# Closing stage of the kernel: where the second token tile's final sums live in PSUM, and how the scalar, vector and tensor engines take turns on those banks

A Trainium2 kernel in raw Bass, reviewed for correctness before it was run.

## The reference

~~~python
import jax, jax.numpy as jnp
from jax import lax
import numpy as np
D_MODEL = 2048
BATCH = 1
SEQ = 256
DEPTH = 2
CHUNK = 64
EPS = 1e-6
A_BLOCK = 128
A_GROUPS = 4
A_WIDTH = D_MODEL // 2
A_GROUP_DIM = A_WIDTH // A_GROUPS
B_WINDOWS = (2, 4, 8, 16)
B_GROUPS = len(B_WINDOWS)
B_WIDTH = D_MODEL // 2
B_GROUP_DIM = B_WIDTH // B_GROUPS
EVEN_IN = 2 * A_WIDTH + B_WIDTH
EVEN_MIX = A_WIDTH + B_WIDTH
C_HEADS = 16
C_HEAD_DIM = 128
C_WIDTH = C_HEADS * C_HEAD_DIM
Q_BLOCK = 128
ODD_IN = 3 * C_WIDTH + C_HEADS
D_FF = 5632
CONV_WIDTH = 3
N_EVEN = (DEPTH + 1) // 2
N_ODD = DEPTH // 2
kernel_name = 'hybrid_gmlp_pool_fox_encoder'
def rms_norm(x, g):
    x32 = x.astype(jnp.float32)
    y = x32 * lax.rsqrt(jnp.mean(x32 * x32, axis=-1, keepdims=True) + EPS)
    return (y * g.astype(jnp.float32)).astype(x.dtype)
def group_layer_norm(v, g, b):
    v32 = v.astype(jnp.float32)
    mu = jnp.mean(v32, axis=-1, keepdims=True)
    var = jnp.mean(jnp.square(v32 - mu), axis=-1, keepdims=True)
    y = (v32 - mu) * lax.rsqrt(var + EPS) * g.astype(jnp.float32) + b.astype(jnp.float32)
    return y.astype(v.dtype)
def block_causal_mask(n):
    c = jnp.arange(n) // CHUNK
    return c[:, None] >= c[None, :]
def spatial_gating(z, ln_g, ln_b, w_s, b_s):
    bsz, s, _ = z.shape
    u = z[..., :A_WIDTH]
    v = z[..., A_WIDTH:].reshape(bsz, s, A_GROUPS, A_GROUP_DIM)
    v = group_layer_norm(v, ln_g, ln_b)
    v = v.reshape(bsz, s // A_BLOCK, A_BLOCK, A_GROUPS, A_GROUP_DIM)
    w = jnp.where(block_causal_mask(A_BLOCK)[None], w_s, jnp.zeros((), w_s.dtype))
    gate = jnp.einsum('gts,bnsgd->bntgd', w, v) + b_s.T[None, None, :, :, None]
    return u * gate.reshape(bsz, s, A_WIDTH)
def multiscale_pool(p, w_pool, scale):
    bsz, s, _ = p.shape
    p = p.reshape(bsz, s, B_GROUPS, B_GROUP_DIM)
    pos = jnp.arange(s)
    outs = []
    for j, w in enumerate(B_WINDOWS):
        xg = p[:, :, j, :]
        x32 = xg.astype(jnp.float32)
        cs = jnp.cumsum(x32, axis=1)
        lagged = jnp.pad(cs, ((0, 0), (w, 0), (0, 0)))[:, :s]
        count = jnp.minimum(pos + 1, w).astype(jnp.float32)[None, :, None]
        d = ((cs - lagged) / count - x32).astype(p.dtype)
        outs.append(d @ w_pool[j])
    return jnp.concatenate(outs, axis=-1) * scale
def forgetting_attention(q, k, v, log_f):
    bsz, s, h, dh = q.shape
    c = jnp.cumsum(log_f, axis=1).transpose(0, 2, 1)
    scale = dh ** -0.5
    outs = []
    for i in range(s // Q_BLOCK):
        q0 = i * Q_BLOCK
        kl = q0 + Q_BLOCK
        logits = jnp.einsum('bqhd,bkhd->bhqk', q[:, q0:kl], k[:, :kl]).astype(jnp.float32) * scale
        logits = logits + c[:, :, q0:kl, None] - c[:, :, None, :kl]
        causal = (q0 + jnp.arange(Q_BLOCK))[:, None] >= jnp.arange(kl)[None, :]
        logits = jnp.where(causal, logits, -jnp.inf)
        probs = jax.nn.softmax(logits, axis=-1).astype(v.dtype)
        outs.append(jnp.einsum('bhqk,bkhd->bqhd', probs, v[:, :kl]))
    return jnp.concatenate(outs, axis=1)
def conv_ffn(h, w_up, conv_w, conv_b, w_down):
    s = h.shape[1]
    up = h @ w_up
    padded = jnp.pad(up, ((0, 0), (CONV_WIDTH - 1, 0), (0, 0)))
    conv = conv_b
    for j in range(CONV_WIDTH):
        conv = conv + padded[:, j:j + s] * conv_w[j]
    gate, val = conv[..., :D_FF], conv[..., D_FF:]
    return (jax.nn.silu(gate) * val) @ w_down
def setup_inputs(seed: int = 0) -> dict:
    key = jax.random.key(seed)
    ks = jax.random.split(key, 20)
    f32 = jnp.float32
    def nrm(k, shape, scale):
        return jax.random.normal(k, shape, f32) * scale
    return {
        'x': nrm(ks[0], (BATCH, SEQ, D_MODEL), 1.0),
        'norm_mix_g': 1.0 + nrm(ks[1], (DEPTH, D_MODEL), 0.05),
        'norm_ffn_g': 1.0 + nrm(ks[2], (DEPTH, D_MODEL), 0.05),
        'final_norm_g': 1.0 + nrm(ks[3], (D_MODEL,), 0.05),
        'w_in_even': nrm(ks[4], (N_EVEN, D_MODEL, EVEN_IN), D_MODEL ** -0.5),
        'ln_v_g': 1.0 + nrm(ks[5], (N_EVEN, A_GROUPS, A_GROUP_DIM), 0.05),
        'ln_v_b': nrm(ks[6], (N_EVEN, A_GROUPS, A_GROUP_DIM), 0.02),
        'w_spatial': nrm(ks[7], (N_EVEN, A_GROUPS, A_BLOCK, A_BLOCK), A_BLOCK ** -0.5),
        'b_spatial': 1.0 + nrm(ks[8], (N_EVEN, A_GROUPS, A_BLOCK), 0.1),
        'w_pool': nrm(ks[9], (N_EVEN, B_GROUPS, B_GROUP_DIM, B_GROUP_DIM), B_GROUP_DIM ** -0.5),
        'pool_scale': 1.0 + nrm(ks[10], (N_EVEN, B_WIDTH), 0.1),
        'w_out_even': nrm(ks[11], (N_EVEN, EVEN_MIX, D_MODEL), EVEN_MIX ** -0.5),
        'w_in_odd': nrm(ks[12], (N_ODD, D_MODEL, ODD_IN), D_MODEL ** -0.5),
        'b_forget': jax.random.uniform(ks[13], (N_ODD, C_HEADS), f32, 1.0, 5.0),
        'w_out_odd': nrm(ks[14], (N_ODD, C_WIDTH, D_MODEL), C_WIDTH ** -0.5),
        'w_up': nrm(ks[15], (DEPTH, D_MODEL, 2 * D_FF), D_MODEL ** -0.5),
        'conv_w': nrm(ks[16], (DEPTH, CONV_WIDTH, 2 * D_FF), CONV_WIDTH ** -0.5),
        'conv_b': nrm(ks[17], (DEPTH, 2 * D_FF), 0.02),
        'w_down': nrm(ks[18], (DEPTH, D_FF, D_MODEL), D_FF ** -0.5),
    }
def reference(x, norm_mix_g, norm_ffn_g, final_norm_g, w_in_even, ln_v_g, ln_v_b,
              w_spatial, b_spatial, w_pool, pool_scale, w_out_even, w_in_odd,
              b_forget, w_out_odd, w_up, conv_w, conv_b, w_down):
    bsz, s, _ = x.shape
    for i in range(DEPTH):
        h = rms_norm(x, norm_mix_g[i])
        if i % 2 == 0:
            e = i // 2
            p = h @ w_in_even[e]
            z = jax.nn.gelu(p[..., :2 * A_WIDTH], approximate=False)
            y_a = spatial_gating(z, ln_v_g[e], ln_v_b[e], w_spatial[e], b_spatial[e])
            y_b = multiscale_pool(p[..., 2 * A_WIDTH:], w_pool[e], pool_scale[e])
            mix = jnp.concatenate([y_a, y_b], axis=-1) @ w_out_even[e]
        else:
            o = i // 2
            p = h @ w_in_odd[o]
            q = p[..., :C_WIDTH].reshape(bsz, s, C_HEADS, C_HEAD_DIM)
            k = p[..., C_WIDTH:2 * C_WIDTH].reshape(bsz, s, C_HEADS, C_HEAD_DIM)
            v = p[..., 2 * C_WIDTH:3 * C_WIDTH].reshape(bsz, s, C_HEADS, C_HEAD_DIM)
            f_logit = (p[..., 3 * C_WIDTH:] + b_forget[o]).astype(jnp.float32)
            log_f = jax.nn.log_sigmoid(f_logit)
            att = forgetting_attention(q, k, v, log_f).reshape(bsz, s, C_WIDTH)
            mix = att @ w_out_odd[o]
        x = x + mix
        x = x + conv_ffn(rms_norm(x, norm_ffn_g[i]), w_up[i], conv_w[i], conv_b[i], w_down[i])
    return rms_norm(x, final_norm_g)
_drawn_inputs = setup_inputs
def setup_inputs(seed=0):
    import zlib
    import numpy as np
    out = dict(_drawn_inputs(seed))
    spreads = {}
    factors = {'ln_v_g': 3.074, 'ln_v_b': 7.312, 'conv_b': 3.409}
    for name, (base, spread) in spreads.items():
        noise = np.random.default_rng([zlib.crc32(name.encode()), seed]).standard_normal(out[name].shape)
        drawn = base * np.exp(spread * noise) if base else spread * noise
        out[name] = __import__('jax').numpy.asarray(drawn.astype(out[name].dtype))
    for name, factor in factors.items():
        out[name] = (out[name] * factor).astype(out[name].dtype)
    return out
~~~

## The kernel before

This version failed with a data race:

~~~text
PsumBankConflict: PSUM bank conflict (core 0): Activation READ(ps_turned) and the earlier DVE READ(ps_turned) both use PSUM bank 0, partitions 0-31, and nothing orders them: the earlier instruction is DVE instruction #2031 and engine Activation is only synchronized with DVE instructions through #2030. Two engines may not access one 2048-byte PSUM bank within the same 32-partition quadrant at the same time, reads included and whether or not their bytes overlap (here partitions 0-127 on DVE and 0-127 on Activation): the bank is one single-ported RAM per partition and the hardware does not arbitrate. On trn2 the NEFF runs to completion and NRT reports TRAINIUM_NC_ERROR_TYPE_PSUM_COLLISION (NRT_EXEC_COMPLETED_WITH_ERR, code 1004), a colliding read can return corrupted data and a colliding Activation or DVE write is mostly dropped; measured for every pairing of a PE write, an Activation read or write and a DVE read or write in one block, clean across quadrants and across banks. Order the two with a semaphore wait, or put them on different banks. (neuron-cc's scheduler fences such pairs, in a pass concourse does not run; Tile serializes the accesses to each PSUM bank.)
Prior Instruction I-4900 : DVE TensorTensor wait:S[last_sums_done]>=5 out=[dt.float32@w_raw_set+2048:[[8192, 128], [1, 512]]] in=[dt.float32@ps_turned_set:[[2048, 128], [1, 512]], dt.float32@work_set:[[5760, 128], [1, 512]]] op=AluOpType.mult  update:S[second_token_tile_times_gain]++1
[cut]
~~~

Parts that the change does not touch are left out, as marked.

~~~python
from contextlib import ExitStack
import concourse.bass as bass
from concourse import mybir
ALU = mybir.AluOpType
ACT = mybir.ActivationFunctionType
F32 = mybir.dt.float32
F32R = mybir.dt.float32r
AX_X = mybir.AxisListType.X
P = 128
RING = 4
LEAD = 3
PIECE = 2048
KC = 16
TOK = 256
EPS = 1e-6
MASKED = -3.0e38
def at(const, step=0, r=0):
    return const if isinstance(r, int) and r == 0 else r * step + const
def value(eng, expr):
    return expr if isinstance(expr, int) else eng.snap(expr)
def build(nc, x_in, norm_mix_g, norm_ffn_g, final_norm_g, w_in_even, ln_v_g, ln_v_b, w_spatial,
          b_spatial, w_pool, pool_scale, w_out_even, w_in_odd, b_forget, w_out_odd, w_up, conv_w,
          conv_b, w_down, out, c_dram):
    D = x_in.shape[2]
    FF = w_down.shape[1]
    HEADS = b_forget.shape[1]
    FT = FF // P
    GROUP = 4
    NG = FT // GROUP
    AW = D // 2
    AG = ln_v_g.shape[1]
    GD = AW // AG
    assert (D, FF, GD, HEADS) == (2048, 5632, 256, 16) and x_in.shape[1] == TOK
    N_V0 = 0
    N_POOL = 8
    N_U = [(16, 17), (18, 20), (21, 22), (23, 24)]
    N_WPOOL = 19
    N_GATE = [20, 21, 22, 24]
    N_OUT0 = 25
    N_FFN = [41, 41 + 132 + 64]
    N_MIX1 = N_FFN[0] + 12 * NG
    N_OUT1 = N_MIX1 + 48
    N_END = N_FFN[1] + 12 * NG
# ... lines 44 to 47 left out
    Q_POOL, Q_U, Q_WPOOL = 0, [4, 9, 10, 11], 5
    Q_FFN = [12, 12 + 4 * NG + 16]
# ... lines 50 to 53 left out
    GAIN = [0, 2 * KC, KC, 3 * KC]
    X_READY = [0, A_OUT0, A_FFN[0] + 4 * (NG - 1), A_OUT1, A_FFN[1] + 4 * (NG - 1)]
    Q_READY = [0, Q_FFN[0], Q_MIX1, Q_FFN[1], Q_FFN[1] + 4 * NG]
    FFN_LINKS, HEAD_LINKS = 4, 4
    W_IN0, W_OUT0, W_IN1, W_OUT1 = (by_rows(w[0]) for w in (w_in_even, w_out_even, w_in_odd, w_out_odd))
    W_UP = [by_rows(w_up[l]) for l in range(2)]
    W_DOWN = [by_rows(w_down[l]) for l in range(2)]
    W_POOL = w_pool[0].rearrange("g (k p) n -> p (g k) n", p=P)
    X_IN = x_in[0].rearrange("(t p) d -> p t d", p=P)
    OUT = out[0].rearrange("(t p) d -> p t d", p=P)
    with ExitStack() as ctx:
        def sb(name, shape, dt=F32):
            return ctx.enter_context(nc.sbuf_tensor(name, shape, dt))
        def sem(name):
            return ctx.enter_context(nc.semaphore(name))
        psT = ctx.enter_context(nc.psum_tensor("ps_turned", [P, 4, 512], F32))
        psA = ctx.enter_context(nc.psum_tensor("ps_straight", [P, 4, 512], F32))
        x = sb("x", [P, 2, D])
        H = sb("h_split", [P, KC, 2 * TOK], F32R)
        Y = sb("y_split", [P, KC, 2 * TOK], F32R)
        raw = sb("w_raw", [P, RING, PIECE])
        wh = sb("w_high", [P, RING, PIECE], F32R)
        wl = sb("w_low", [P, RING, PIECE], F32R)
        wf_split = sb("wf_split", [P, KC, 3 * HEADS], F32R)
        cols = sb("feature_columns", [P, 88])
# ... lines 79 to 92 left out
        inv_count = small[:, 120:136]
        spare = work[:, 3584:4096].rearrange("p (m t) -> p m t", m=2)
        z = work[:, 0:2048].rearrange("p (t d) -> p t d", t=2)
        rows = work[0:88, 5184:5312]
        conv_rows = work[0:2 * FT, 2048:3072].rearrange("p (l j c) -> p l j c", l=2, j=4)
        WT = work[:, 2048:2560].rearrange("p (g t) -> p g t", g=AG)
# ... lines 99 to 123 left out
        final_g = work[:, 0:2048]
        xT = [work[:, c0:c0 + 1024].rearrange("p (k t) -> p k t", k=4) for c0 in (0, 1024, 2048, 4096)]
        scaled = raw[:, 0:2, :]
        part = small[:, 152:154]
        last_half = small[:, 154:155]
        OUT_PARTS = [(0, 256), (256, 768), (768, 1408)]
        s_raw = [sem(f"raw_landed{i}") for i in range(RING)]
        s_x = [sem(f"x_landed{i}") for i in range(4)]
        s_gains = sem("mixer_gains_landed")
# ... lines 133 to 201 left out
        s_pr = sem("probs_ready")
        s_inv = sem("row_sums_inverted")
        s_ptc = sem("probs_turned")
        s_att = sem("att_done")
        s_atthi = sem("att_high")
        s_attlo = sem("att_low")
        s_last = sem("last_sums_done")
        s_xlast = sem("last_sums_added")
        s_begun = sem("second_token_tile_put_in_psum")
        s_scaled = sem("second_token_tile_times_gain")
        s_sqlast = sem("last_squares_summed")
        s_part = sem("early_mean_squares_ready")
        s_sdlast = sem("final_root_ready")
        s_final = sem("final_rstd_ready")
        s_fin0 = sem("vector_part_ready")
        s_fin1 = sem("scalar_part_ready")
        s_out = sem("out_stored")
        s_vc = sem("vector_chain")
        s_ac = sem("scalar_chain")
        def quad(w, q, c):
            return w[:, 4 * q:4 * q + 4, 512 * c:512 * c + 512]
        def half(w, k, c):
            return w[:, 8 * k:8 * k + 8, c:c + 256]
        def turned_bank(s, n, kk):
            if s in (1, 3) or (s, n) in ((0, 3), (2, 3)):
                return xT[n if s else 0][:, kk, :]
            return psT[:, 2 * (n % 2) + kk // 2, TOK * (kk % 2):TOK * (kk % 2) + TOK]
        block = ctx.enter_context(nc.Block())
        @block.sync
        def _(sp):
            def load(c, src, r=0):
                if not (isinstance(r, int) and c < RING):
                    sp.wait_ge(s_low, at(c - RING + 1, 12, r))
                kk = src.shape[1]
                sp.dma_start(raw[:, c % RING, :].rearrange("p (k n) -> p k n", k=kk), src)\
                    .then_inc(s_raw[c % RING], 16)
            piece0 = raw[:, 0, :].rearrange("p (k n) -> p k n", k=4)
            src = quad(W_IN0, 0, 2)
            sp.dma_start(x[:, :, 0:256], X_IN[:, :, 0:256]).then_inc(s_x_a, 16)
            sp.dma_start(x[:, :, 256:512], X_IN[:, :, 256:512]).then_inc(s_x[0], 16)
            sp.dma_start(piece0[:, 0:2, :], src[:, 0:2, :]).then_inc(s_raw_a, 16)
            sp.dma_start(piece0[:, 2:4, :], src[:, 2:4, :]).then_inc(s_raw[0], 16)
            for q in range(1, 4):
                if q == 1:
                    load(N_V0 + 1, quad(W_IN0, 0, 3))
                sp.dma_start(x[:, :, 512 * q:512 * q + 512], X_IN[:, :, 512 * q:512 * q + 512]).then_inc(s_x[q], 16)
                if q < 3:
                    load(N_V0 + 1 + q, quad(W_IN0, 1, 1 + q))
            sp.dma_start(rows[32:64, :], norm_ffn_g.rearrange("l (m p) -> (l m) p", p=P)).then_inc(s_rows, 16)
            sp.dma_start(rows[64:72, :], pool_scale[0].rearrange("(m p) -> m p", p=P)).then_inc(s_rows, 16)
            sp.dma_start(rows[72:80, :], ln_v_g[0].rearrange("g (m p) -> (g m) p", p=P)).then_inc(s_rows, 16)
            sp.dma_start(rows[80:88, :], ln_v_b[0].rearrange("g (m p) -> (g m) p", p=P)).then_inc(s_rows, 16)
            for l in range(2):
                sp.dma_start(conv_rows[:, l, 0:3, :], conv_w[l].rearrange("j (m p) -> m j p", p=P)).then_inc(s_conv, 16)
                sp.dma_start(conv_rows[:, l, 3, :], conv_b[l].rearrange("(m p) -> m p", p=P)).then_inc(s_conv, 16)
# ... lines 257 to 271 left out
            def load_ffn(l):
                B = N_FFN[l]
# ... lines 274 to 311 left out
            for t in range(2):
                for h, (c0, c1) in enumerate(OUT_PARTS):
                    sp.wait_ge(s_fin0, len(OUT_PARTS) * t + h + 1)
                    sp.dma_start(OUT[:, t, c0:c1], scaled[:, t, c0:c1]).then_inc(s_out, 16)
            sp.wait_ge(s_out, 2 * 16 * (len(OUT_PARTS) + 1))
        @block.gpsimd
# ... lines 318 to 350 left out
        def _(a):
# ... lines 352 to 358 left out
            def high(c, r=0):
                s = c % RING
                if isinstance(r, int) and c >= N_END:
                    return
                a.wait_ge(s_raw[s], at(16 * (c // RING + 1), 16 * 12 // RING, r))
                if not (isinstance(r, int) and c < RING):
                    a.wait_ge(s_used, at(c - RING + 1, 12, r))
                a.activation(wh[:, s, :], raw[:, s, :], ACT.Copy).then_inc(s_high, 1)
            def copy_low_half(q, slot, c, r=0, bank=None):
                if c is not None:
                    a.wait_ge(s_used, at(c + 1, 12, r))
                if not (isinstance(r, int) and q == 0):
                    a.wait_ge(s_added, at(q, 4, r))
                src = psT[:, 2 * slot:2 * slot + 2, TOK:] if bank is None else psA[:, bank:bank + 2, TOK:]
                fenced(a.activation(spare, src, ACT.Copy), s_spare, at(q + 1, 4, r))
            def squares(s, n):
                if s == 0:
# ... lines 376 to 409 left out
            a.wait_ge(s_raw[0], 16)
            a.activation(wh[:, 0, PIECE // 2:], raw[:, 0, PIECE // 2:], ACT.Copy).then_inc(s_high, 1)
            squares(0, 0)
            for n in range(1, 3):
# ... lines 414 to 506 left out
            def act_high(l, pair, g, free, r=0, to=0):
# ... lines 508 to 510 left out
                y = 4 * to + 2 * pair
                fenced(a.activation(Y[:, y:y + 2, 0:TOK], act, ACT.Copy), s_acthi, at(i + 1, 2, r))
            def ffn(l):
                B, Q, s = N_FFN[l], Q_FFN[l], 1 + 2 * l
# ... lines 515 to 550 left out
                for k in range(16):
# ... lines 552 to 563 left out
                    if l == 0 and k == 10:
                        a.wait_ge(s_wf, 32)
                        twice = wf_raw.rearrange("p (k h) -> p k h", k=KC).unsqueeze(2).to_broadcast([P, KC, 2, HEADS])
                        fenced(a.activation(wf_split[:, :, 0:2 * HEADS].rearrange("p k (i h) -> p k i h", i=2), twice,
                                            ACT.Copy), s_wfs, 1)
                    if k in (2, 4, 6, 8):
                        scale_last_tap(l, k // 2 - 1, g)
# ... lines 571 to 591 left out
            def head_scale(hh, r=0):
                a.wait_ge(s_inv, at(hh + 1, 4, r))
                a.activation(probs[:, 0:P], probs[:, 0:P], ACT.Copy, scale=rinv[:, 0:1])
                fenced(a.activation(probs[:, P:3 * P], probs[:, P:3 * P], ACT.Copy, scale=rinv[:, 1:2]), s_pr,
                       at(hh + 1, 4, r))
            def head_high(hh, bank, r=0):
                a.wait_ge(s_att, at(hh + 1, 4, r))
                fenced(a.activation(Y[:, bass.ds(at(hh, 4, r), 1), 0:TOK].rearrange("p a t -> p (a t)"), bank[:, 0:TOK],
                                    ACT.Copy), s_atthi, at(hh + 1, 4, r))
            def heads_of_group(first, r=0):
                c = N_MIX1 + 12 * first
                for k in range(12):
# ... lines 604 to 611 left out
                    if first == 0 and k == 5:
                        a.wait_ge(s_f, 1)
                        a.activation(f_xl, psA[0:HEADS, 2, TOK:], ACT.Copy).then_inc(s_fT, 1)
                        fenced(a.activation(f_wl, psA[2 * HEADS:3 * HEADS, 2, 0:TOK], ACT.Copy), s_fT, 2)
                        a.wait_ge(s_fl, 1)
                        link(a.activation(fe, fe, ACT.Exp))
                        fenced(a.activation(fe, fe, ACT.Ln, bias=1.0), s_fe, 1)
                    if first and k in (0, 2, 4, 6):
                        head_high(hh - 4 + k // 2, psA[:, 3, :], r)
                    high(c + k + LEAD, r)
                    if k == 7:
# ... lines 623 to 627 left out
                        for t in range(2):
                            ins = a.activation(v[:, t, :], psA[:, t, :], ACT.Copy, scale=rstd[:, t:t + 1])
                        fenced(ins, s_vr, at(first + 1, 1, r))
                    if first and k in (1, 3):
                        head_exp(hh - 2 + k // 2, r)
                        head_scale(hh - 2 + k // 2, r)
                    if k in (9, 11):
                        head_exp(hh + (k - 9) // 2, r)
                        head_scale(hh + (k - 9) // 2, r)
                    if k in ((5, 7, 9, 11) if first else (6, 7, 9, 11)):
                        j = (k - 5) // 2
                        copy_low_half(Q_MIX1 + 4 * first + j, j % 2, c + k, r)
            heads_of_group(0)
            with a.Fori(0, 3) as r:
                heads_of_group(1, r)
            for k in range(16):
                if k in (0, 2, 4, 6):
                    head_high(12 + k // 2, {0: psA[:, 3, :], 2: psT[:, 1, :]}.get(k, psT[:, 3, :]))
                if k in (10, 12, 15):
                    turned_high(3, {10: 0, 12: 1, 15: 2}[k])
                high(N_OUT1 + k + LEAD)
                if k in (1, 3):
                    head_exp(14 + k // 2)
                    head_scale(14 + k // 2)
                if k in (8, 9, 12):
                    squares(3, {8: 0, 9: 1, 12: 2}[k])
            ffn(1)
            def begin_sums(n):
                a.wait_ge(s_xadd, A_FFN[1] + 4 * (NG - 2) + n + 1)
                if n == 0:
                    a.wait_ge(s_added, Q_FFN[1] + 4 * NG)
                a.activation(psT[:, n, :], x[:, 1, 512 * n:512 * n + 512], ACT.Copy).then_inc(s_begun, 1)
            def square_of_sums(i, n, c0, c1, total):
                a.wait_ge(s_last, i + 1)
                fenced(a.activation(spare.rearrange("p m t -> p (m t)")[:, 0:c1 - c0], psT[:, n, c0:c1], ACT.Square,
                                    accum_out=total), s_sqlast, i + 1)
            def last_square(t, n):
                i = 4 * t + n
                a.wait_ge(s_xlast, i + 1)
                fenced(a.activation(spare.rearrange("p m t -> p (m t)"), x[:, t, 512 * n:512 * n + 512], ACT.Square,
                                    accum_out=ssq[:, t, n:n + 1]), s_sqlast, i + 1)
            def last_root(t):
                a.wait_ge(s_part, t + 1)
                fenced(a.activation(sd[:, t:t + 1], last_half if t else ssq[:, t, 3:4], ACT.Sqrt, bias=part[:, t:t + 1],
                                    scale=1.0 / D),
                       s_sdlast, t + 1)
            def finish(t):
                a.wait_ge(s_final, t + 1)
                fenced(a.activation(scaled[:, t, 1408:D], scaled[:, t, 1408:D], ACT.Copy, scale=rstd[:, t:t + 1]),
                       s_fin1, t + 1)
                a.dma_start(OUT[:, t, 1408:D], scaled[:, t, 1408:D]).then_inc(s_out, 16)
            for n in range(4):
                begin_sums(n)
            for n in range(4):
                last_square(0, n)
            last_root(0)
            square_of_sums(4, 0, 0, 512, ssq[:, 1, 0:1])
            finish(0)
            for n in range(1, 3):
                square_of_sums(4 + n, n, 0, 512, ssq[:, 1, n:n + 1])
            square_of_sums(7, 3, 0, 256, ssq[:, 1, 3:4])
            square_of_sums(8, 3, 256, 512, last_half)
            last_root(1)
            finish(1)
        @block.vector
        def _(ve):
            def fenced(ins, s, count):
                ins.then_inc(s, 1)
                ve.wait_ge(s, count)
            chain = {"n": 0, "r": 0, "step": 0}
            def link(ins):
                chain["n"] += 1
                fenced(ins, s_vc, at(chain["n"], chain["step"], chain["r"]))
            def low(c, r=0):
                if isinstance(r, int) and c >= N_END:
                    return
                s = c % RING
                ve.wait_ge(s_high, at(c + 1, 12, r))
                if not (isinstance(r, int) and c < RING):
                    ve.wait_ge(s_used, at(c - RING + 1, 12, r))
                ve.tensor_tensor(wl[:, s, :], raw[:, s, :], wh[:, s, :].bitcast(F32), ALU.subtract).then_inc(s_low, 1)
            def add_halves(to, q, slot, r=0, bank=None):
                ve.wait_ge(s_spare, at(q + 1, 4, r))
                src = psT[:, 2 * slot:2 * slot + 2, 0:TOK] if bank is None else psA[:, bank:bank + 2, 0:TOK]
                fenced(ve.tensor_tensor(to, src, spare, ALU.add), s_added, at(q + 1, 4, r))
            def per_token(ap, factor):
                return ve.tensor_tensor(ap, ap, factor.unsqueeze(1).to_broadcast([P, 2, TOK]), ALU.mult)
            def split_low(y, src, high_done, count, signal):
                ve.wait_ge(high_done, count)
# ... lines 717 to 743 left out
            def add_to_x(i, n, c, r=0, sums=None):
                ve.wait_ge(s_used, at(c + 1, 12, r))
                for t in range(2):
                    xc = x[:, t, 512 * n:512 * n + 512]
                    ins = ve.tensor_tensor(xc, xc, psA[:, 2 * (i % 2) + t, :] if sums is None else sums[:, t, :], ALU.add)
                fenced(ins, s_xadd, at(i + 1, 4, r))
            def mean_square(s):
# ... lines 751 to 774 left out
            ve.wait_ge(s_vec, 1)
            fenced(ve.tensor_copy(cols[:, 0:32], psA[:, 2, 0:32]), s_cols, 1)
            turned_low(0, 0)
            for n in range(3):
# ... lines 779 to 781 left out
            def spatial_weights():
                for l in range(2):
                    ve.wait_ge(s_vec, l + 2)
                    if l == 0:
                        link(ve.tensor_copy(cols[:, 32:88], psT[:, 2, 8 * FT + 32:8 * FT + 88]))
                    link(ve.tensor_copy(taps[:, l, :, :], psT[:, 2 + l, 0:4 * 2 * FT].rearrange("p (j m) -> p j m", j=4)))
                ve.wait_ge(s_spT, 1)
                link(ve.tensor_copy(WT, psT[:, 0, :].rearrange("p (g t) -> p g t", g=AG)))
                fenced(ve.memset(WT[64:P, :, 0:64], 0.0), s_WT, 1)
                ve.tensor_reduce(w_row[0:64, :], w_sp[0:64, :, 0:64], AX_X, ALU.add)
                link(ve.tensor_reduce(w_row[64:P, :], w_sp[64:P, :, :], AX_X, ALU.add))
            ve.wait_ge(s_const, 4)
            def pool_windows(j):
                W = 2 << j
# ... lines 796 to 822 left out
            def gate(j):
# ... lines 824 to 831 left out
                for m in range(2):
                    i = 2 * j + m
                    link(ve.scalar_tensor_tensor(
                        out=gt[:, m, :], in0=psA[:, j, TOK * m:TOK * m + TOK],
                        scalar=cols[:, 72 + i:73 + i], in1=gt[:, m, :], op0=ALU.mult, op1=ALU.add))
                ve.wait_ge(s_gelu, j + 1)
# ... lines 838 to 1034 left out
            def heads_of_group(first, r=0):
                c, hh = N_MIX1 + 12 * first, 4 * first
                for k in range(12):
# ... lines 1038 to 1048 left out
                    if first and k in (0, 2, 4, 6):
                        head_low(hh - 4 + k // 2, psA[:, 3, :], r)
                    if k == 10:
                        head_blocks(hh, r)
                    h = hh - 2 + k // 2 if first and k in (1, 3) else hh + (k - 9) // 2 if k in (9, 11) else None
                    if h is not None:
                        head_logits(h, psA[:, 2, :], r)
                    if first == 0 and k == 5:
                        ve.wait_ge(s_fT, 2)
                        link(ve.tensor_tensor(fl, psA[0:HEADS, 2, 0:TOK], f_xl, ALU.add))
                        link(ve.tensor_tensor(fl, fl, f_wl, ALU.add))
                        link(ve.tensor_tensor(fl, fl, rstdT[0:HEADS, :], ALU.mult))
# ... lines 1061 to 1085 left out
            for k in range(16):
                if k in (0, 2, 4):
                    head_blocks(13 + k // 2)
                if k in (0, 2, 4, 6):
                    head_low(12 + k // 2, {0: psA[:, 3, :], 2: psT[:, 1, :]}.get(k, psT[:, 3, :]))
                if k in (1, 3):
                    head_logits(14 + k // 2, psT[:, 2, :])
                if k in (10, 12, 15):
                    turned_low(3, {10: 0, 12: 1, 15: 2}[k])
                low(N_OUT1 + k + LEAD)
                if k in (1, 3):
                    head_inverse(14 + k // 2)
                if k in (7, 8, 11, 15):
                    c = {7: 0, 8: 1, 11: 2, 15: 3}[k]
                    add_to_x(A_OUT1 + c, c, N_OUT1 + k, sums=psT if c == 2 else None)
                if k in (7, 8, 9, 10, 12, 13):
                    c = {7: 0, 8: 0, 9: 1, 10: 1, 12: 2, 13: 2}[k]
                    turn_blocks(3, c, (0, 1) if k in (7, 9, 12) else (2, 3))
            ffn(1)
            def last_add(t, n):
                i = 4 * t + n
                ve.wait_ge(s_last, i + 1)
                xc = x[:, t, 512 * n:512 * n + 512]
                fenced(ve.tensor_tensor(xc, xc, (psT if t else psA)[:, n, :], ALU.add), s_xlast, i + 1)
                if i == 0:
                    ve.wait_ge(s_fg, 16)
                ins = ve.tensor_tensor(scaled[:, t, 512 * n:512 * n + 512], xc, final_g[:, 512 * n:512 * n + 512], ALU.mult)
                if n == 3:
                    link(ins)
            def gain_times_sums(i, n, c0, c1):
                ve.wait_ge(s_last, i + 1)
                fenced(ve.tensor_tensor(scaled[:, 1, 512 * n + c0:512 * n + c1], psT[:, n, c0:c1],
                                        final_g[:, 512 * n + c0:512 * n + c1], ALU.mult), s_scaled, i - 3)
            def early_mean_squares(t):
                early = 4 * t + 3 + t
                ve.wait_ge(s_sqlast, early)
                link(ve.tensor_reduce(part[:, t:t + 1], ssq[:, t, 0:3 + t], AX_X, ALU.add))
                fenced(ve.tensor_scalar(part[:, t:t + 1], part[:, t:t + 1], 1.0 / D, EPS, ALU.mult, ALU.add), s_part, t + 1)
            def finish(t):
                y, m, u = rr[:, t:t + 1], ms[:, t:t + 1], nt[:, t:t + 1]
                ve.wait_ge(s_sqlast, 4 + 5 * t)
                link(ve.tensor_scalar(m, last_half if t else ssq[:, t, 3:4], 1.0 / D, part[:, t:t + 1], ALU.mult, ALU.add))
                ve.wait_ge(s_sdlast, t + 1)
                link(ve.reciprocal(y, sd[:, t:t + 1]))
                link(ve.scalar_tensor_tensor(out=u, in0=y, scalar=m, in1=y, op0=ALU.mult, op1=ALU.mult))
                link(ve.tensor_scalar(u, u, -0.5, 1.5, ALU.mult, ALU.add))
                fenced(ve.tensor_tensor(rstd[:, t:t + 1], y, u, ALU.mult), s_final, t + 1)
                for c0, c1 in OUT_PARTS:
                    chunk = scaled[:, t, c0:c1]
                    ve.tensor_scalar(chunk, chunk, rstd[:, t:t + 1], None, ALU.mult).then_inc(s_fin0, 1)
            for n in range(4):
                last_add(0, n)
                if n == 3:
                    early_mean_squares(0)
            gain_times_sums(4, 0, 0, 512)
            finish(0)
            for n in range(1, 3):
                gain_times_sums(4 + n, n, 0, 512)
            gain_times_sums(7, 3, 0, 256)
# ... lines 1145 to 1148 left out
        def _(pe):
            def turned_half(c, k, slot, acts, r=0, ps=psT):
                s = c % RING
                hi = wh[:, s, :].rearrange("p (k n) -> p k n", k=8)
                lo = wl[:, s, :].rearrange("p (k n) -> p k n", k=8)
# ... lines 1154 to 1163 left out
            def wide_products(hi, k, slot, acts, narrow_ran, ps=psT):
                for m in range(2):
                    for kk in range(8):
                        K = 8 * k + kk
                        ins = pe.matmul(ps[:, 2 * slot + m, :], hi[:, kk, P * m:P * m + P], acts[:, K, :],
                                        start=(K == 0 and not narrow_ran), stop=(K == KC - 1), skip_group_check=True)
                return ins
            def narrow_products(lo, k, slot, acts, opens, ps=psT):
                for m in range(2):
                    for kk in range(8):
                        K = 8 * k + kk
                        ins = pe.matmul(ps[:, 2 * slot + m, TOK:], lo[:, kk, P * m:P * m + P], acts[:, K, 0:TOK],
                                        start=(K == 0 and opens), stop=(K == KC - 1), skip_group_check=True)
                return ins
            def turned_panel(c, j, acts, r=0):
                slot = j % 2
                hi = [wh[:, (c + k) % RING, :].rearrange("p (k n) -> p k n", k=8) for k in range(2)]
                lo = [wl[:, (c + k) % RING, :].rearrange("p (k n) -> p k n", k=8) for k in range(2)]
                if j % 2 == 0:
                    for k in range(2):
# ... lines 1184 to 1188 left out
                else:
# ... lines 1190 to 1192 left out
                    for k in range(2):
                        wide_products(hi[k], k, slot, acts, True).then_inc(s_used, 1)
            def straight_quad(c, slot, acts, k0, first, last, r=0, ps=psA):
                s = c % RING
                hi = wh[:, s, :].rearrange("p (k n) -> p k n", k=4)
                lo = wl[:, s, :].rearrange("p (k n) -> p k n", k=4)
                def product(t, kk, weights, al, begin, end):
                    a0 = P * t + (TOK if al else 0)
                    return pe.matmul(ps[:, 2 * slot + t, :], acts[:, k0 + kk, a0:a0 + P], weights[:, kk, :],
                                     start=begin, stop=end)
                pe.wait_ge(s_high, at(c + 1, 12, r))
# ... lines 1204 to 1230 left out
            def warm(count):
                for _ in range(count):
                    pe.matmul(psA[:, 3, 0:P], ident[:, :], ones[:, :], start=True, stop=True)
            def first_quad():
                hi = wh[:, 0, :].rearrange("p (k n) -> p k n", k=4)
                lo = wl[:, 0, :].rearrange("p (k n) -> p k n", k=4)
                for kk in range(4):
# ... lines 1238 to 1243 left out
                    for t in range(2):
                        for al in (0, TOK):
                            pe.matmul(psA[:, t, :], H[:, kk, al + P * t:al + P * t + P], hi[:, kk, :],
                                      start=(kk == 0 and al == 0), stop=False)
                pe.wait_ge(s_low, 1)
                for t in range(2):
                    for kk in range(4):
                        ins = pe.matmul(psA[:, t, :], H[:, kk, P * t:P * t + P], lo[:, kk, :], start=False, stop=False)
                ins.then_inc(s_used, 1)
            pe.wait_ge(s_const, 3)
            warm(6)
            pe.wait_ge(s_gains, 16)
            pe.transpose(psA[:, 2, 0:32], rows[0:32, :], ident[0:32, 0:32]).then_inc(s_vec, 1)
            transpose_x(0, 0)
            warm(5)
            for q in range(4):
                for c in range(2):
# ... lines 1261 to 1269 left out
                    if n == 4:
                        pe.wait_ge(s_rows, 16 * 4)
                        pe.transpose(psT[:, 2, 8 * FT:8 * FT + 88], rows, ident[0:88, 0:88])
                        pe.wait_ge(s_conv, 16 * 4)
                        for l in range(2):
                            for j in range(4):
                                ins = pe.transpose(psT[:, 2 + l, 2 * FT * j:2 * FT * j + 2 * FT], conv_rows[:, l, j, :],
                                                   ident[0:2 * FT, 0:2 * FT])
                            ins.then_inc(s_vec, 1)
                        pe.wait_ge(s_sp, 16)
                        for g in range(AG):
                            ins = pe.transpose(psT[:, 0, P * g:P * g + P], w_sp[:, g, :], ident[:, :])
                        ins.then_inc(s_spT, 1)
            pe.wait_ge(s_WT, 1)
# ... lines 1284 to 1288 left out
            def pool_product(g):
                s = N_WPOOL % RING
                hi = wh[:, s, :].rearrange("p (k n) -> p k n", k=8)
                lo = wl[:, s, :].rearrange("p (k n) -> p k n", k=8)
# ... lines 1293 to 1298 left out
                for m in range(2):
                    bank = psA[:, 2 * (g % 2) + m, :]
                    for kk in range(2):
                        K = 2 * g + kk
# ... lines 1303 to 1307 left out
            for j in range(4):
# ... lines 1309 to 1315 left out
                if j == 1:
                    pe.wait_ge(s_zn, 1)
                    pe.wait_ge(s_added, Q_WPOOL + 4)
                    for g in range(AG):
                        for m in range(2):
                            for b in range(2):
                                c0 = TOK * m + P * b
                                ins = pe.matmul(psA[:, g, c0:c0 + P], z[:, b, GD * g + P * m:GD * g + P * m + P],
                                                WT[:, g, :], start=(c0 == 0), stop=True, skip_group_check=True)
                    ins.then_inc(s_gate, 1)
            for n, (c, q) in enumerate(OUT0_ORDER):
# ... lines 1327 to 1340 left out
                    pe.wait_ge(s_actlo, 22 * l + 2 * g + 2)
                else:
                    pe.wait_ge(s_actlo, at(22 * l + 2 * g + 2, 2, r))
                for n in range(4):
                    i = A_FFN[l] + 4 * g + n
                    pe.wait_ge(s_xadd, at(i - 1, 4, r))
                    straight_quad(c + n, n % 2, Y, 4 * frm, True, True, r)
                    if transposes and n >= 1:
                        transpose_x(2, n - 1)
            def last_down(c):
                pe.wait_ge(s_actlo, 4 * NG)
                pe.wait_ge(s_added, Q_FFN[1] + 4 * NG)
                for n in range(4):
                    if n % 2 == 0:
                        pe.wait_ge(s_xadd, A_FFN[1] + 4 * (NG - 2) + 3 + n // 2)
                    bank, s = psA[:, n, :], (c + n) % RING
                    hi = wh[:, s, :].rearrange("p (k n) -> p k n", k=4)
                    lo = wl[:, s, :].rearrange("p (k n) -> p k n", k=4)
                    pe.wait_ge(s_high, c + n + 1)
                    for kk in range(4):
                        pe.matmul(bank, Y[:, 4 + kk, 0:P], hi[:, kk, :], start=(kk == 0), stop=False)
                        pe.matmul(bank, Y[:, 4 + kk, TOK:TOK + P], hi[:, kk, :], start=False, stop=False)
                    pe.wait_ge(s_low, c + n + 1)
                    for kk in range(4):
                        ins = pe.matmul(bank, Y[:, 4 + kk, 0:P], lo[:, kk, :], start=False, stop=(kk == 3))
                    ins.then_inc(s_last, 1)
                for n, c0, c1 in ((0, 0, 512), (1, 0, 512), (2, 0, 512), (3, 0, 256), (3, 256, 512)):
                    bank, s = psT[:, n, c0:c1], (c + n) % RING
                    hi = wh[:, s, :].rearrange("p (k n) -> p k n", k=4)
                    lo = wl[:, s, :].rearrange("p (k n) -> p k n", k=4)
                    pe.wait_ge(s_begun, n + 1)
                    for kk in range(4):
                        pe.matmul(bank, Y[:, 4 + kk, P:TOK], hi[:, kk, c0:c1], start=False, stop=False,
                                  skip_group_check=True)
                        pe.matmul(bank, Y[:, 4 + kk, TOK + P:2 * TOK], hi[:, kk, c0:c1], start=False, stop=False,
                                  skip_group_check=True)
                    for kk in range(4):
                        ins = pe.matmul(bank, Y[:, 4 + kk, P:TOK], lo[:, kk, c0:c1], start=False, stop=(kk == 3),
                                        skip_group_check=True)
                    ins.then_inc(s_last, 1)
            def ffn(l):
                B, s = N_FFN[l], 1 + 2 * l
                for k in range(2):
                    pe.wait_ge(s_turned, 4 * s + 2 + 2 * k)
                    for j in range(4):
                        if k == 0:
                            pe.wait_ge(s_xadd, X_READY[s] + max(j + 1, 3))
                        turned_half(B + 4 * k + j, k, j % 2, H, ps=psA if j >= 2 else psT)
                with pe.Fori(0, NG - 2) as r:
                    panel(l, 1, 0, B + 8, r)
                    panel(l, 1, 1, B + 10, r)
                    down(l, 0, B + 12, r)
                    panel(l, 1, 2, B + 16, r)
                    panel(l, 1, 3, B + 18, r)
                for j in range(4):
                    panel(l, NG - 1, j, B + 116 + 2 * j)
                down(l, NG - 2, B + 124)
                if l == 0:
# ... lines 1399 to 1424 left out
            def forget_sums():
                pe.wait_ge(s_wfs, 2)
                pe.wait_ge(s_turned, 12)
                for k in range(KC):
                    ins = pe.matmul(psA[0:3 * HEADS, 2, :], wf_split[:, k, :], H[:, k, :], start=(k == 0),
                                    stop=(k == KC - 1))
                ins.then_inc(s_f, 1)
            SB, AB = psA[:, 2, :], psA[:, 3, :]
# ... lines 1433 to 1468 left out
            for n, (c, q) in enumerate(OUT1_ORDER):
# ... lines 1470 to 1476 left out
                pe.wait_ge(s_attlo, 14 if n == 6 else 4 * q + 4)
                straight_quad(N_OUT1 + n, 0 if c == 2 else c % 2, Y, 4 * q, q == 0, q == 3, ps=psT if c == 2 else psA)
                if n in (0, 2):
                    scores(14 + n // 2, psT[:, 2, :], 3)
                if n in (1, 3, 5):
                    attend(13 + n // 2, psT[:, 1 if n == 1 else 3, :], 3)
            ffn(1)
NAMES = ["x", "norm_mix_g", "norm_ffn_g", "final_norm_g", "w_in_even", "ln_v_g", "ln_v_b", "w_spatial", "b_spatial",
         "w_pool", "pool_scale", "w_out_even", "w_in_odd", "b_forget", "w_out_odd", "w_up", "conv_w", "conv_b", "w_down"]
def kernel(**inputs):
# ... lines 1487 to 1491 left out
    for name in NAMES:
        a = np.ascontiguousarray(inputs[name])
        arrays[f"in_{name}"] = a
        args.append(nc.dram_tensor(f"in_{name}", a.shape, mybir.dt.from_np(a.dtype), kind="ExternalInput").ap())
    result = nc.dram_tensor("result", arrays["in_x"].shape, F32, kind="ExternalOutput").ap()
    c_dram = nc.dram_tensor("c_rows", (arrays["in_b_forget"].shape[1], arrays["in_x"].shape[1]), F32,
                            kind="Internal").ap()
    build(nc, *args, result, c_dram)
    r = run_bass_kernel_spmd(nc, [arrays], core_ids=[0])
    return r.results[0]["result"]
~~~

## The change

The last down projection of the second token tile is accumulated in PSUM on top of the residual, which the scalar engine copies there first. Squares and the product with the final gain are then taken straight from PSUM. The change puts the last 256 columns in bank 0 of `psA`, which the first token tile has finished with, so the two halves of the last panel no longer share a bank. It also makes the vector engine's gain product wait for the scalar engine's square, so the two never read one bank together.

~~~diff
--- before.py
+++ after.py
@@ -225,8 +225,10 @@
         def turned_bank(s, n, kk):
             if s in (1, 3) or (s, n) in ((0, 3), (2, 3)):
                 return xT[n if s else 0][:, kk, :]
             return psT[:, 2 * (n % 2) + kk // 2, TOK * (kk % 2):TOK * (kk % 2) + TOK]
+        def last_sums(n, c0, c1):
+            return psA[:, 0, 0:256] if c0 else psT[:, n, c0:c1]
         block = ctx.enter_context(nc.Block())
         @block.sync
         def _(sp):
             def load(c, src, r=0):
@@ -651,16 +653,18 @@
                     head_scale(14 + k // 2)
                 if k in (8, 9, 12):
                     squares(3, {8: 0, 9: 1, 12: 2}[k])
             ffn(1)
-            def begin_sums(n):
+            def begin_sums(n, c0, c1):
                 a.wait_ge(s_xadd, A_FFN[1] + 4 * (NG - 2) + n + 1)
                 if n == 0:
                     a.wait_ge(s_added, Q_FFN[1] + 4 * NG)
-                a.activation(psT[:, n, :], x[:, 1, 512 * n:512 * n + 512], ACT.Copy).then_inc(s_begun, 1)
+                if c0:
+                    a.wait_ge(s_xlast, 1)
+                a.activation(last_sums(n, c0, c1), x[:, 1, 512 * n + c0:512 * n + c1], ACT.Copy).then_inc(s_begun, 1)
             def square_of_sums(i, n, c0, c1, total):
                 a.wait_ge(s_last, i + 1)
-                fenced(a.activation(spare.rearrange("p m t -> p (m t)")[:, 0:c1 - c0], psT[:, n, c0:c1], ACT.Square,
+                fenced(a.activation(spare.rearrange("p m t -> p (m t)")[:, 0:c1 - c0], last_sums(n, c0, c1), ACT.Square,
                                     accum_out=total), s_sqlast, i + 1)
             def last_square(t, n):
                 i = 4 * t + n
                 a.wait_ge(s_xlast, i + 1)
@@ -675,12 +679,15 @@
                 a.wait_ge(s_final, t + 1)
                 fenced(a.activation(scaled[:, t, 1408:D], scaled[:, t, 1408:D], ACT.Copy, scale=rstd[:, t:t + 1]),
                        s_fin1, t + 1)
                 a.dma_start(OUT[:, t, 1408:D], scaled[:, t, 1408:D]).then_inc(s_out, 16)
-            for n in range(4):
-                begin_sums(n)
+            for n in range(3):
+                begin_sums(n, 0, 512)
+            begin_sums(3, 0, 256)
             for n in range(4):
                 last_square(0, n)
+                if n == 0:
+                    begin_sums(3, 256, 512)
             last_root(0)
             square_of_sums(4, 0, 0, 512, ssq[:, 1, 0:1])
             finish(0)
             for n in range(1, 3):
@@ -1112,10 +1119,10 @@
                 ins = ve.tensor_tensor(scaled[:, t, 512 * n:512 * n + 512], xc, final_g[:, 512 * n:512 * n + 512], ALU.mult)
                 if n == 3:
                     link(ins)
             def gain_times_sums(i, n, c0, c1):
-                ve.wait_ge(s_last, i + 1)
-                fenced(ve.tensor_tensor(scaled[:, 1, 512 * n + c0:512 * n + c1], psT[:, n, c0:c1],
+                ve.wait_ge(s_sqlast, i + 1)
+                fenced(ve.tensor_tensor(scaled[:, 1, 512 * n + c0:512 * n + c1], last_sums(n, c0, c1),
                                         final_g[:, 512 * n + c0:512 * n + c1], ALU.mult), s_scaled, i - 3)
             def early_mean_squares(t):
                 early = 4 * t + 3 + t
                 ve.wait_ge(s_sqlast, early)
@@ -1364,12 +1371,12 @@
                     for kk in range(4):
                         ins = pe.matmul(bank, Y[:, 4 + kk, 0:P], lo[:, kk, :], start=False, stop=(kk == 3))
                     ins.then_inc(s_last, 1)
                 for n, c0, c1 in ((0, 0, 512), (1, 0, 512), (2, 0, 512), (3, 0, 256), (3, 256, 512)):
-                    bank, s = psT[:, n, c0:c1], (c + n) % RING
+                    bank, s = last_sums(n, c0, c1), (c + n) % RING
                     hi = wh[:, s, :].rearrange("p (k n) -> p k n", k=4)
                     lo = wl[:, s, :].rearrange("p (k n) -> p k n", k=4)
-                    pe.wait_ge(s_begun, n + 1)
+                    pe.wait_ge(s_begun, n + 1 + c0 // 256)
                     for kk in range(4):
                         pe.matmul(bank, Y[:, 4 + kk, P:TOK], hi[:, kk, c0:c1], start=False, stop=False,
                                   skip_group_check=True)
                         pe.matmul(bank, Y[:, 4 + kk, TOK + P:2 * TOK], hi[:, kk, c0:c1], start=False, stop=False,
~~~

## The check

The check is the build for the chip, then a run in the instruction-level simulator with its race detector on. The run must end, and the outputs must be finite and agree with the reference within bounds. The ways it can end:

A. it passes
B. a data race: two accesses to the same memory (SBUF, PSUM or DRAM) that nothing orders, a PSUM bank conflict among them
C. a semaphore race: a wait that different increments can meet, or an increment or clear that is not ordered with a wait and can change what the wait sees
D. deadlock or hang: instructions wait on each other for ever, whether the build finds the cycle, the simulator stops, or the run times out
E. NaN or inf turns up in an output or on the way
F. wrong values: finite, but they differ from the reference by more than the check allows
G. a read of memory that was never written or still holds another tile's data, or an access out of bounds
H. the build refuses the kernel: no space, an operand or instruction that the hardware rules do not allow, or a check of the builder such as low-precision accumulation
I. the chip stops the program with an error

## The review, before the run

**Reported conflict.** ACT's `square_of_sums(4, ...)` and DVE's `gain_times_sums(4, ...)` both read `psT` bank 0 after `s_last >= 5`. DVE now waits `ve.wait_ge(s_sqlast, i + 1)`.
- `s_sqlast` is raised only by ACT. `last_square(0, 0..3)` gives 1 to 4, and squares 4 to 8 give 5 to 9.
- The value `i + 1` is therefore exactly the square of the same columns. ACT waited for `s_last >= i + 1` before it, so the matmuls reach DVE transitively.

**`psA` bank 0, the new tenant.** This is the place that deserves the least trust.
- PE writes it for tile 0 and raises `s_last` to 1.
- DVE's `last_add(0, 0)` reads it and raises `s_xlast` to 1.
- ACT seeds it after `a.wait_ge(s_xlast, 1)` and raises `s_begun` to 5.
- PE accumulates after `n + 1 + c0 // 256` = 3 + 1 + 1 = 5 and raises `s_last` to 9.
- ACT squares it (`s_sqlast` 9), then DVE multiplies.

Every hand-over has its wait. Meanwhile `last_add(0, 1..3)` and PE's tile-0 work use `psA` banks 1 to 3, which are separate banks.

**`psT` bank 3.** PE's last half no longer writes here while ACT squares columns 0:256. Banks 0 to 2 follow seed, matmul, square, gain, one engine at a time.

**`s_begun` counts.** Three full seeds give 1 to 3, `begin_sums(3, 0, 256)` gives 4 and the moved half gives 5. PE waits for 1, 2, 3, 4, 5. One engine raises it in order, so no wait has two possible sources.

**Written-bits.** The Trainium skill's PSUM page says ScalarE writes leave these bits alone, so a seed counts only where they are already set.
- `psT`: in even panels `wide_products` opens across 512 columns. In odd panels the narrow half opens columns 256: and the wide half then writes all 512. Either way the bits end up set on all 128 partitions.
- `psA` bank 0: tile 0's matmul with `start=(kk == 0)` covers all 512 columns.

Every `start=False` product therefore adds to the seed, and no later `start=True` touches these banks.

**Seeds against earlier readers.** `begin_sums(0)` waits for `s_added` at `Q_FFN[1] + 4 * NG`, so the last `add_halves` is done with `psT`. `s_xadd` at X+n+1 makes the chosen columns of `x[:, 1]` current. Only `x[:, 0]` is written afterwards.

**Deadlock.**
- Tile 0 on PE does not need `s_begun`, so `s_xlast` reaches 1 and ACT gets past the moved seed.
- DVE's `gain_times_sums(4)` needs square 5, which ACT issues after `last_root(0)`. That needs `s_part` 1, which DVE has already raised.
- ACT's `finish(0)` needs `s_final` 1. DVE raises it after gain 4, and square 4 precedes `finish(0)` on ACT.
- Squares 7 and 8 precede `last_root(1)`, which needs `s_part` 2 from `s_sqlast >= 8`.

No cycle is found. The tail of the vector block is hidden, but `finish(1)` needs 9, which ACT reaches without that tail.

**Shapes.** For (3, 256, 512) the seed is `x[:, 1, 1792:2048]`, the output is `psA[:, 0, 0:256]`, and the weights are `hi[:, kk, 256:512]`. Gain and output use 1792:2048. All are 256 wide. The gain product has one PSUM input.

**SBUF.** `scaled` lies over raw slots 0 and 1. Each `low` waited for `s_high`, and `last_add` waits for its own `s_xlast` before it writes `scaled`, so both readers have finished. `spare` is only ACT's scratch by now. `s_scaled` takes `i - 3` = 1 to 5. `s_out` totals 8 DMAs × 16 = 128, as waited.

**Numerics.** `part[:, 1]` sums four entries, `last_half` adds the fifth, and a Newton step refines the root. The seed is an fp32 copy. Values from this path were not seen in the failed run, which leaves a small risk.

Chances: A 86%, B 5%, C 1%, D 2%, E 1%, F 3%, G 1%, H 1%, I 0%.

Forecast: A.

## The result

The version passed the check. It also gave the right result on a Trainium2 chip.

## Why

**What the earlier run decides.** The failed version had ACT's `square_of_sums(4, ...)` and DVE's `gain_times_sums(4, ...)` both waiting only for `s_last >= 5` before reading `psT` bank 0. The tool named this pair of reads. The change replaces DVE's wait with `ve.wait_ge(s_sqlast, i + 1)`.

Only ACT raises `s_sqlast`. The four `last_square(0, n)` calls bring it to 4, and squares 4 to 8 bring it to 5 to 9. So `i + 1` is the value that completion of the square over the same columns produces. DVE still follows PE, because that square first waited for `s_last >= i + 1`. A wait for `i` would have let both engines read the bank together again (not run).

**No cycle from the new wait.** In code order ACT runs `last_root(0)`, then square 4, then `finish(0)`. DVE runs `early_mean_squares(0)`, then gain 4, then `finish(0)`.
- ACT's `last_root(0)` needs `s_part` 1, which DVE raises before gain 4.
- DVE's gain 4 needs square 4, which ACT issues before it waits for `s_final` 1.

Had square 4 stood after ACT's `finish(0)`, ACT would have waited for `s_final` while DVE waited for `s_sqlast` 5: a deadlock (not run).

**The last 256 columns.** Before the change PE wrote `psT[:, 3, 256:512]` after raising `s_last` for columns 0:256. ACT's square could then read that bank during the write. `last_sums` sends the second half to `psA[:, 0, 0:256]`. The shown message reports another conflict and does not name this pair.

The new home changes hands in a closed chain:
- PE finishes tile 0's sums (`s_last` 1), and DVE's `last_add(0, 0)` reads them (`s_xlast` 1).
- ACT seeds the bank. The added `a.wait_ge(s_xlast, 1)` orders this, and so does `last_square(0, 0)`, which ACT issues just before and which waits for the same value. Dropping either wait alone would leave the seed's order intact (not run).
- PE accumulates (`s_last` 9), ACT squares (`s_sqlast` 9), and the gain product for `i = 8`, whose call is among the lines left out, would wait for 9.

DVE's other tile-0 reads are in `psA` banks 1 to 3, so the seed does not meet them.

**The seed count.** ACT now issues five seeds: three full banks, columns 0:256, and the moved half. PE waits with `pe.wait_ge(s_begun, n + 1 + c0 // 256)`, which gives 1, 2, 3, 4, 5. With the old `n + 1` the last group would have waited for 4. Its matmuls could then have met ACT's write in `psA` bank 0, and the seed could have landed over them (not run).

**The written-bits.** The second token tile's final products all use `start=False`, so the seed counts only where the bits are already set. By the Trainium skill's PSUM page, a ScalarE write does not change them. For `psA` bank 0, tile 0's products with `start=(kk == 0)` cover all 512 columns and 128 partitions, so the bits are set when the seed arrives. Columns that no matmul had written since the bank's last `start=True` would have had their seed overwritten, giving finite wrong values (not run).

**What stays open.** The printed lines do not fully show how the last panels set the bits in `psT`, nor the end of the vector block. The pass and the right result on the chip agree with the account but do not isolate those lines. No run removes a single wait, so, beyond the order that the failed version lacked, which waits are strictly needed rests on reading.

## On a chip

The race detector goes by what orders two accesses, not by one run's timing, as its message on the failed version shows, so its pass speaks for the bank hand-overs. A simulator pass alone leaves open whether the bits under a seed are on the chip as the simulator holds them; the Trainium skill's PSUM page says the chip does not arbitrate collisions and does not guard the bits. Here the right result on a Trainium2 chip was reported as well, which supports both points for this kernel but does not prove every timing.

## The review in hindsight

The forecast was right. The deciding step was to count `s_sqlast` and find that "The value `i + 1` is therefore exactly the square of the same columns", and then to follow `psA` bank 0 from tile 0's sums to the last gain product with a wait at each hand-over. The deadlock paragraph rightly placed square 4 before ACT's `finish(0)`, which the new wait depends on.

One flaw is small but real. The same paragraph says that gain 4 "needs square 5", a slip for square 4, which raises `s_sqlast` to 5; square 5 itself stands after ACT's `finish(0)`, so waiting for it would have been a deadlock. For the seed's order the review names only `a.wait_ge(s_xlast, 1)`, which is right but leaves out that `last_square(0, 0)`, issued just before it on the same engine, already waits for that value. Its line on `psT`, "Either way the bits end up set on all 128 partitions", was put as settled although the calls that open those banks are only partly printed. The result agrees with it.

## What to carry to other kernels

When two engines both only read one PSUM bank, order them too: let the second wait for the first one's completion, not merely for the producer both of them share. After adding such a wait, list both engines' instructions in code order and check that the awaited one stands before anything that needs the waiter. When a bank gets a new tenant, follow it from the last read of the old one, recount every semaphore whose number of increments changed, and check that the written-bits under a `start=False` product that must add to a seed or an earlier sum were set by an earlier matmul over the same columns and not cleared since by a `start=True` elsewhere in that bank.
